# Stacked feed-forward, recurrent, convolution and attention blocks with residual normalisation

A Trainium2 kernel in Tile, and a series of changes to it. Each change is traced through the code, then its result is given.

The activations stay in SBUF as eight [128, 512] views `X` of one tile, and each stage adds its result to them. Weights are loaded by DMA and split into a high and a low F32R part, so `mm3` forms each product on TensorE as three matmuls that accumulate in PSUM tiles of kinds `m`, `o` and `t`. ScalarE and VectorE evacuate these tiles and compute norms, gates and softmax, with some adds on GpSimd. In `odd`, attention is woven first with the convolutions and then with the output products of acts 0 to 2; those products go to `PART`, and `evac` later adds to them the sums of acts 3 to 7, which `odd` forms for m below 3 and `finish` for the rest. The framework derives all semaphores from the tile accesses, and a pool slot passes on when the last access to its tile is done.

## The inputs

The reference program's inputs, by name, type and shape:

~~~text
x: float32 [1, 512, 1024]
norm_ffn1: float32 [1, 1024]
w_ffn1_gu: float32 [1, 1024, 5632]
w_ffn1_down: float32 [1, 2816, 1024]
norm_mix: float32 [1, 1024]
w_in: float32 [1, 1024, 7168]
conv_w: float32 [1, 4, 1024]
conv_b: float32 [1, 1024]
lru_w_gates: float32 [1, 2, 2, 16, 64, 64]
lru_b_gates: float32 [1, 2, 2, 1024]
lru_lambda: float32 [1, 2, 1024]
q_norm: float32 [1, 64]
k_norm: float32 [1, 64]
rel_pos_bias: float32 [1, 16, 15, 31]
w_out: float32 [1, 1024, 1024]
norm_ffn2: float32 [1, 1024]
w_ffn2_gu: float32 [1, 1024, 5632]
w_ffn2_down: float32 [1, 2816, 1024]
norm_g_2: float32 [2, 4, 1024]
rel_bias_2: float32 [32, 8]
w_in_even_2: float32 [1, 1024, 3072]
w_out_even_2: float32 [1, 1024, 1024]
w_sc_2: float32 [1, 3, 512]
w_in_odd_2: float32 [1, 1024, 2560]
w_out_odd_2: float32 [1, 1024, 1024]
w_cc_2: float32 [1, 31, 512]
b_cc_2: float32 [1, 512]
ln_cc_g_2: float32 [1, 512]
ln_cc_b_2: float32 [1, 512]
w_up_2: float32 [2, 1024, 5632]
w_ffn_conv_2: float32 [2, 3, 2816]
b_ffn_conv_2: float32 [2, 2816]
w_down_2: float32 [2, 2816, 1024]
~~~

## The kernel

This version passes the check below. Parts that the changes do not touch are left out, as marked.

~~~python
import math
from contextlib import ExitStack
import numpy as np
import concourse.bass as bass
import concourse.tile as tile
from concourse import mybir
F32 = mybir.dt.float32
F32R = mybir.dt.float32r
AF = mybir.ActivationFunctionType
ALU = mybir.AluOpType
PSUM = bass.MemoryType.PSUM
DRAM = bass.MemoryType.DRAM
P = 128
S = 512
D = 1024
KD = D // P
DFF = 2816
KF = DFF // P
EPS = 1e-6
NEG = -1.0e30
NH = 16
DH = 64
CAUSAL = [(0, n + 1) for n in range(4)]
GELU_C = math.sqrt(2.0 / math.pi)
WARM = 10
HALVES = (slice(0, S // 2), slice(S // 2, S))
WHOLE = slice(0, S)
class Split:
    def __init__(self, raw, lo):
        self.raw, self.lo, self.shape = raw, lo, raw.shape
    def __getitem__(self, i):
        return Split(self.raw[i], self.lo[i])
    def rearrange(self, *a, **kw):
        return Split(self.raw.rearrange(*a, **kw), self.lo.rearrange(*a, **kw))
class Net:
    def __init__(self, ctx, tc, ins):
        self.ctx, self.tc, self.nc, self.ins = ctx, tc, tc.nc, ins
        pool = lambda name, **kw: ctx.enter_context(tc.tile_pool(name=name, **kw))
# ... lines 39 to 56 left out
        self.V = self.cp.tile([P, n], F32, name="vecs")
        nc.sync.dma_start(self.V[:, 0:KD], ins["vecs"][:, 0:KD])
        self.XA = self.xp.tile([P, KD, S], F32, name="x")
        self.X = [self.XA[:, k, :] for k in range(KD)]
        self.ones = self.cp.tile([P, P], F32, name="ones")
        nc.vector.memset(self.ones, 1.0)
        self.epst = self.cp.tile([P, 1], F32, name="epst")
        nc.vector.memset(self.epst, EPS)
        self.ident = self.cp.tile([P, P], F32, name="ident")
# ... lines 66 to 70 left out
    def consts(self):
        self.nc.sync.dma_start(self.V[:, KD:], self.ins["vecs"][:, KD:])
        self.nc.sync.dma_start(self.ident, self.ins["ident"])
        self.spread = self.cp.tile([P, P], F32, name="spread")
        self.nc.vector.tensor_scalar(self.spread, self.ident, -0.5, None, ALU.mult)
    def psum(self, kind="m", bank=None):
        if kind == "o":
            self.turn = 1 - self.turn if bank is None else bank
            return self.ps[kind].tile([P, S], F32, name="pso", tag=f"o{self.turn}", bufs=1)
        return self.ps[kind].tile([P, S], F32, name=f"ps{kind}", tag=kind)
    def vec(self, name, i):
        o, n = VEC_OFF[name]
        return self.V[:, o + i : o + i + 1]
    def tmp(self, name="t", n=S, dt=F32):
        return self.tp.tile([P, n], dt, name=name, tag="t")
    def wload(self, src, alloc=None, cuts=None):
        nc = self.nc
        n = math.prod(src.shape[1:])
        src, second = (src.raw, src.lo) if isinstance(src, Split) else (src, None)
        raw = self.wp.tile([P, 1024], F32, name="raw", tag="raw", bufs=3)
        if cuts is None:
            dst = raw[:, :n]
            if len(src.shape) == 3:
                dst = dst.rearrange("p (m k) -> p m k", m=src.shape[1])
            nc.sync.dma_start(dst, src)
        if alloc is None:
            his = [self.wp.tile([P, 1024], F32R, name="whi", tag="whi", bufs=3)[:, :n]]
            los = [self.wp.tile([P, 1024], F32R, name="wlo", tag="wlo", bufs=3)[:, :n]]
        else:
            his, los = alloc()
        if cuts is not None:
            his, los = ([t[:, a:b] for a, b in zip((0,) + cuts, cuts)] for t in (his[0], los[0]))
        out, c0 = [], 0
        for hi, lo in zip(his, los):
            c = slice(c0, c0 + hi.shape[1])
            if cuts is not None:
                nc.sync.dma_start(raw[:, c], src[:, c])
                self.load_x(HALVES[0], c0 // P, c.stop // P)
            nc.scalar.copy(hi, raw[:, c])
            if second is not None:
                dst = lo
                if len(src.shape) == 3:
                    dst = dst.rearrange("p (m k) -> p m k", m=src.shape[1])
                nc.sync.dma_start(dst.bitcast(F32), second)
            else:
                nc.vector.tensor_tensor(out=lo, in0=raw[:, c], in1=hi.bitcast(F32), op=ALU.subtract)
            out += [(hi[:, f : f + P], lo[:, f : f + P]) for f in range(0, hi.shape[1], P)]
            c0 = c.stop
        return out
    def presplit(self, name):
        nc, src = self.nc, self.ins[name]
        lo = self.dp.tile(list(src.shape), F32, name=name + "_lo")
        self.ins[name] = Split(src, lo)
        for m in range(src.shape[0]):
            raw = self.wp.tile([P, 1024], F32, name="raw", tag="raw", bufs=3)
            nc.sync.dma_start(raw, src[m])
            low = raw.bitcast(F32R)
            for c in (slice(0, S), slice(S, 2 * S)):
                hi = self.tmp("hi", dt=F32R)
                nc.scalar.copy(hi, raw[:, c])
                nc.vector.tensor_tensor(out=low[:, c], in0=raw[:, c], in1=hi.bitcast(F32), op=ALU.subtract)
            nc.sync.dma_start(lo[m], raw)
            yield
    def split(self, pool, src, tag, name="sp", bufs=None, eng=None):
        nc = self.nc
        hi = pool.tile([P, S], F32R, name=name + "h", tag=tag, bufs=bufs)
        lo = pool.tile([P, S], F32R, name=name + "l", tag=tag, bufs=bufs)
        nc.scalar.copy(hi, src)
        (eng or nc.vector).tensor_tensor(out=lo, in0=src, in1=hi.bitcast(F32), op=ALU.subtract)
        return hi, lo
    def mm3(self, out, w, x, start, stop):
        nc = self.nc
        nc.tensor.matmul(out, w[0], x[0], start=start, stop=False)
        nc.tensor.matmul(out, w[1], x[0], start=False, stop=False)
        nc.tensor.matmul(out, w[0], x[1], start=False, stop=stop)
    def mmk(self, out, w, acts, ks, c, first, last):
        for k in ks:
            self.mm3(out, w[k - min(ks)], [a[:, c] for a in acts[k]], k == first, k == last)
    def proj(self, src, acts, kind="m", key=None):
        if key in self.ready:
            return self.ready.pop(key)
        ps = self.psum(kind)
        K = len(acts)
        for k0 in range(0, K, 8):
            ks = range(k0, min(K, k0 + 8))
            w = self.wload(src[:, k0 * P : ks.stop * P])
            ks = self.order or ks
            self.mmk(ps, w, acts, ks, WHOLE, ks[0] if self.order else 0, ks[-1] if self.order else K - 1)
        return ps
    def begin(self, tiles, allocs=(), before=lambda c: None, after=lambda: None, first=None):
        load = lambda: [
            self.wload(
                src, a, (2 * P, 4 * P, 8 * P) if first and i == 0 else None)
            for i, ((_, src), a) in enumerate(zip(tiles, [None] * 3 + list(allocs)))]
        w = None
        for c in HALVES:
            before(c)
            if w is None:
                w = load()
                if first:
                    first()
                ps = [self.psum(kind) for _, kind in zip(tiles, "momott")]
            else:
                after()
            for i in range(len(tiles)):
                self.mmk(ps[i][:, c], w[i], self.H, range(KD), c, 0, KD - 1)
        for (key, _), p in zip(tiles, ps):
            self.ready[key] = p
    def finish(self, src, acts, split, evac, after, pool=None, first=0):
        K = len(acts)
        n = KD - split
        for m in range(n):
            evac(m, self.proj(src[m], acts, "mo"[m % 2], key=("out", m)), WHOLE)
        if not split:
            return after(WHOLE)
        alloc = None
        if pool is not None:
            n1 = (K - first) * P
            alloc = lambda: [[pool.tile([P, n1], F32R, name=nm, tag="w", bufs=2 * split)] for nm in ("oh", "ol")]
        chunks = [range(k0, min(K, k0 + 8)) for k0 in range(first, K, 8)]
        load = lambda m: [self.wload(src[m][:, ks[0] * P : ks.stop * P], alloc) for ks in chunks]
        w = {m: load(m) for m in range(n, KD)} if pool is not None else {}
        i = 0
        for c in HALVES:
            ms = range(n, KD) if c.start == 0 else range(KD - 1, n - 1, -1)
            for m in ms:
                wm = w[m] if m in w else load(m)
                if m == KD - 1:
                    w[m] = wm
                ps = self.psum("mo"[i % 2])[:, 0 : S // 2]
                i += 1
                for ks, wc in zip([self.order] if self.order else chunks, wm):
                    self.mmk(ps, wc, acts, ks, c, ks[0] if self.order else first, ks[-1] if self.order else K - 1)
                evac(m, ps, c, m == ms[-1])
            after(c)
    def stat(self, t, c, first, of="x", direct=False):
        nc = self.nc
        if direct:
            sq = self.tp.tile([P, S // 2], F32, name="sq", tag="sq", bufs=2)
            for h in HALVES:
                if c.start <= h.start < c.stop:
                    nc.scalar.activation(sq, t[:, h], AF.Square)
                    self.sums(sq, h, c, of)
            return
        if first and c.start == 0:
            self.acc[of] = self.tp.tile([P, S], F32, name="acc", tag="acc", bufs=1)
        acc = self.acc[of]
        if first:
            nc.scalar.activation(acc[:, c], t[:, c], AF.Square)
        else:
            sq = self.tmp("sq")
            nc.scalar.activation(sq[:, c], t[:, c], AF.Square)
            nc.vector.tensor_tensor(out=acc[:, c], in0=acc[:, c], in1=sq[:, c], op=ALU.add)
    def stat2(self, ts, c):
        nc = self.nc
        sq = [self.tp.tile([P, S // 2], F32, name="sq", tag="sq", bufs=2) for _ in ts]
        for q, t in zip(sq, ts):
            nc.scalar.activation(q, t[:, c], AF.Square)
        nc.vector.tensor_tensor(out=sq[0], in0=sq[0], in1=sq[1], op=ALU.add)
        self.sums(sq[0], c, c, "x")
    def sums(self, sq, h, c, of):
        new = (of, c.start) not in self.st
        if new:
            self.st[of, c.start] = self.psum("t")
        st = self.st[of, c.start]
        for i, b in enumerate(range(h.start // P, h.stop // P)):
            self.nc.tensor.matmul(
                st[:, b : b + 1], sq[:, i * P : (i + 1) * P], self.ones[:, 0:1], start=new and i == 0, stop=True,
                skip_group_check=True)
    def rnorm(self, of, n, R, c):
        nc = self.nc
        if of in self.acc:
            self.sums(self.acc[of][:, c], c, c, of)
            if c.stop == S:
                del self.acc[of]
        st = self.st.pop((of, c.start))
        b0, b1 = c.start // P, c.stop // P
        T = lambda nm: self.tp.tile([P, 4], F32, name=nm, tag="sm", bufs=8)[:, b0:b1]
        v, u, r, y = T("v"), T("u"), T("r"), T("y")
        nc.vector.tensor_scalar(v, st[:, b0:b1], 1.0 / n, EPS, ALU.mult, ALU.add)
        nc.scalar.activation(u, st[:, b0:b1], AF.Sqrt, bias=self.epst, scale=1.0 / n)
        nc.vector.reciprocal(r, u)
        for b in range(b1 - b0):
            i = slice(b, b + 1)
            nc.vector.scalar_tensor_tensor(y[:, i], r[:, i], v[:, i], r[:, i], ALU.mult, ALU.mult)
        nc.vector.scalar_tensor_tensor(r, y, -3.0, r, ALU.add, ALU.mult)
        bc = self.psum("t")
        for b in range(b0, b1):
            nc.tensor.matmul(
                bc[:, b * P : (b + 1) * P], r[:, b - b0 : b - b0 + 1].to_broadcast([P, P]), self.spread,
                start=b == b0, stop=True, skip_group_check=True)
        if R is not None:
            nc.scalar.copy(R[:, c], bc[:, c])
        return bc
    def new_R(self):
        return self.tp.tile([P, S], F32, name="R", tag="R", bufs=2)
    def alloc_h(self):
        self.H = [[self.hp.tile([P, S], F32R, name=n, tag="h") for n in ("hh", "hl")] for _ in range(KD)]
    def h_scaled(self, spec, k, c):
        nc = self.nc
        g = self.vec(spec[1], spec[2] + k)
        hi, lo = self.H[k]
        nc.scalar.activation(hi[:, c], self.X[k][:, c], AF.Copy, scale=g)
        nc.vector.scalar_tensor_tensor(lo[:, c], self.X[k][:, c], g, hi[:, c].bitcast(F32), ALU.mult, ALU.subtract)
    def prep(self, spec, c):
        nc = self.nc
        if spec[0] == "end":
            return
        if spec[0] == "scaled":
            if c.start == 0:
                self.Rn = self.new_R()
            self.rnorm("x", D, self.Rn, c)
            self.R = self.Rn
            return
        R = self.rnorm("x", D, None, c)
        if c.start == 0:
            self.alloc_h()
        for k in range(KD):
            t = self.tmp("hf")
            nc.vector.scalar_tensor_tensor(
                t[:, c], self.X[k][:, c], self.vec(spec[1], spec[2] + k), R[:, c], ALU.mult, ALU.mult)
            hi, lo = self.H[k]
            nc.scalar.copy(hi[:, c], t[:, c])
            nc.vector.tensor_tensor(out=lo[:, c], in0=t[:, c], in1=hi[:, c].bitcast(F32), op=ALU.subtract)
    def load_x(self, c, k0=0, k1=KD):
        x = self.ins["x"].rearrange("k p s -> p k s")
        for k in range(k0, k1, 4):
            ks = slice(k, min(k1, k + 4))
            self.nc.sync.dma_start(self.XA[:, ks, c], x[:, ks, c])
    def first_prep(self, spec):
        for c in HALVES:
            self.load_x(c)
        self.alloc_h()
        for k in range(KD):
            self.h_scaled(spec, k, WHOLE)
        for k in range(KD):
            self.stat(self.X[k], WHOLE, k == 0)
    def updated(self, nxt, m, c, last=False):
        if nxt[0] == "end":
            return self.nc.sync.dma_start(self.out[m][:, c], self.X[m][:, c])
        if nxt[0] == "scaled":
            if m == 0 and c.start == 0:
                self.alloc_h()
            self.h_scaled(nxt, m, c)
        self.stat(self.X[m], c, m == 0, "x", last)
    def post(self, mix, gname, g0, nxt, c):
        nc = self.nc
        R = self.rnorm("mix", D, None, c)
        for k in range(KD):
            t = mix[k][:, c]
            nc.vector.scalar_tensor_tensor(t, t, self.vec(gname, g0 + k), R[:, c], ALU.mult, ALU.mult)
            eng = nc.gpsimd if nxt[0] == "end" and c.stop == S and k < 6 and k % 3 < 2 else nc.vector
            eng.tensor_tensor(out=self.X[k][:, c], in0=self.X[k][:, c], in1=t, op=ALU.add)
            if nxt[0] == "normed":
                if k % 2:
                    self.stat2(self.X[k - 1 : k + 1], c)
            elif nxt[0] == "scaled":
                if k == 0 and c.start == 0:
                    self.alloc_h()
                self.h_scaled(nxt, k, c)
            else:
                nc.sync.dma_start(self.out[k][:, c], self.X[k][:, c])
        if nxt[0] == "scaled":
            for k in range(0, KD, 2):
                self.stat2(self.X[k : k + 2], c)
    def first_begin(self, tiles, allocs):
        spec = PREP["f1"]
        def before(c):
            if c.start:
                self.load_x(c)
                scaled(c)
        def scaled(c):
            for k in range(KD):
                self.h_scaled(spec, k, c)
        def after():
            self.consts()
            for k in range(KD):
                self.stat(self.X[k], WHOLE, k == 0)
            self.prep(spec, WHOLE)
        self.alloc_h()
        self.begin(tiles, allocs, before, after, lambda: scaled(HALVES[0]))
    def ffn(self, up, down, nxt, conv=None, post=None, extra=None):
        nc, tc = self.nc, self.tc
        with tc.tile_pool(name="mida", bufs=KD) as sa, tc.tile_pool(name="mid", bufs=2 * KF - KD) as sp:
            with tc.tile_pool(name="ft", bufs=2) as fp:
                part = lambda nm: [sp.tile([P, S], F32R, name=nm, tag="s") for _ in range(2)]
# ... lines 357 to 363 left out
                R = self.R
                if conv is not None:
                    pads = [fp.tile([P, S + 2], F32, name=f"pad{i}", bufs=1) for i in range(2)]
# ... lines 367 to 370 left out
                for j in range(KF):
                    pg = self.proj(up[2 * j], h, "m", key=(up.tensor.name, 2 * j))
                    pu = self.proj(up[2 * j + 1], h, "o", key=(up.tensor.name, 2 * j + 1))
                    gp = fp.tile([P, S], F32, name="gp", tag="gp")
# ... lines 375 to 385 left out
                    md = fp.tile([P, S], F32, name="md", tag="md")
# ... lines 387 to 392 left out
            with tc.tile_pool(name="fm", bufs=KD) as mp:
                mix = {}
                def evac(m, ps, c, last=False):
                    if post is None:
                        t = self.tmp("dx")
                        nc.vector.scalar_tensor_tensor(t[:, c], ps, 0.5, R[:, c], ALU.mult, ALU.mult)
                        nc.vector.tensor_tensor(out=self.X[m][:, c], in0=self.X[m][:, c], in1=t[:, c], op=ALU.add)
                        self.updated(nxt, m, c, last)
                    else:
                        if m not in mix:
                            mix[m] = mp.tile([P, S], F32, name="mix", tag="mix")
                        nc.vector.tensor_tensor(out=mix[m][:, c], in0=ps, in1=R[:, c], op=ALU.mult)
                        self.stat(mix[m], c, m == 0, "mix", last)
                def after(c):
                    if post is not None:
                        self.post(mix, *post, nxt, c)
                    self.prep(nxt, c)
                self.finish(down, mids, 3 if nxt[0] == "normed" else 2, evac, after)
    def attention(self, ap, Q, K, V, blocks, step, logits, out, mask=None, lag=1, bank=None):
# ... lines 412 to 414 left out
        for t in range(len(todo) + lag + 1):
# ... lines 416 to 426 left out
            if lag <= t < len(todo) + lag:
# ... lines 428 to 430 left out
                if b == 0:
                    W.append([ap.tile([P, 3 * step + 4, P], F32R, name=f"p{i}", tag=f"p{i}", bufs=2) for i in "hl"])
# ... lines 433 to 456 left out
    def values(self, ap, v):
# ... lines 458 to 463 left out
        V = ap.tile([P, 4, 2, 2, DH], F32R, name="v", tag="v", bufs=2)
# ... lines 465 to 468 left out
    def some(gen, n):
        for _ in range(n):
            if next(gen, StopIteration) is StopIteration:
                return
            yield
    @staticmethod
    def chain(*gens):
        for g in gens:
            if g is not None:
                yield from g
    @staticmethod
    def weave(*gens):
        live = [[g, n, 0] for g, n in gens if g is not None and n]
        while any(i < n for _, n, i in live):
            e = min((e for e in live if e[2] < e[1]), key=lambda e: (e[2] + 0.5) / e[1])
            next(e[0], None)
            e[2] += 1
        for g, _, _ in live:
            for _ in g:
                pass
    def softmax(self, ap, bias):
        nc = self.nc
        def f(a, b, ps, n):
            l = ap.tile([P, n], F32, name="l", tag="l", bufs=2)
            m = ap.tile([P, 1], F32, name="m", tag="m", bufs=8)
            bb = bias(a, b)
            nc.vector.tensor_tensor_reduce(l, ps[:, :n], bb, -1.0, 3.0e38, ALU.add, ALU.min, m)
            den = ap.tile([P, 1], F32, name="den", tag="m", bufs=8)
            nc.scalar.activation(l, l, AF.Exp, bias=m, scale=-1.0, accum_out=den)
            rd = ap.tile([P, 1], F32, name="rd", tag="m", bufs=8)
# ... lines 499 to 502 left out
    def stack_q(self, ap, q, bufs):
        nc = self.nc
        Q = []
        for a in range(2):
            z, y = slice(a * DH, (a + 1) * DH), slice((1 - a) * DH, (2 - a) * DH)
            t = ap.tile([P, S], F32R, name="qs", tag="q", bufs=bufs)
# ... lines 509 to 512 left out
    def stack_k(self, ap, k, bufs, copy):
        nc = self.nc
        K = []
        for a in range(2):
            z, y = slice(a * DH, (a + 1) * DH), slice((1 - a) * DH, (2 - a) * DH)
            kh = ap.tile([P, S], F32R, name="kh", tag="k", bufs=bufs)
            kl = ap.tile([P, S], F32R, name="kl", tag="k", bufs=bufs)
# ... lines 520 to 525 left out
    def softplus_neg(self, pool, lam, n):
        nc = self.nc
        T = lambda nm: pool.tile([P, n], F32, name=nm)
# ... lines 529 to 547 left out
    def lru_conv(self, lp, pad, ps, m):
        nc = self.nc
        nc.scalar.copy(pad[:, 2 : S + 2], ps)
        xc = lp.tile([P, S], F32, name="xc", tag="xc", bufs=1)
# ... lines 552 to 556 left out
    def lru_gates(self, lp, d, m, xc, xs, gw, p2, m4, hb, th):
        nc = self.nc
        pr = []
        for g in range(2):
            ps = self.psum("m")
            self.mm3(ps, gw[2 * d + g], xs, True, True)
            t = th if g == 0 else lp.tile([P, S], F32, name="wx", tag="wx", bufs=2)
# ... lines 564 to 568 left out
        e1 = lp.tile([P, S], F32, name="e1", tag="e1", bufs=1)
# ... lines 570 to 572 left out
        nq = lp.tile([P, S], F32, name="nq", tag="nq", bufs=2)
# ... lines 574 to 579 left out
    def lru_scan(self, yp, st):
# ... lines 581 to 584 left out
        hs = yp.tile([P, S], F32, name="hs", tag="hs", bufs=KD)
# ... lines 586 to 600 left out
    def sigm2(self, ps):
        s = self.tmp("sg")
        self.nc.scalar.activation(s, ps, AF.Tanh, scale=0.5)
        return s
    def mixer1(self, nxt):
        nc, tc, ins = self.nc, self.tc, self.ins
        w_in = ins["w_in"]
        with ExitStack() as ctx:
            pool = lambda name, bufs: ctx.enter_context(tc.tile_pool(name=name, bufs=bufs))
            c1, yp = pool("m1c", 1), pool("m1y", KD)
            inner = ctx.enter_context(ExitStack())
            lp, ap = (inner.enter_context(tc.tile_pool(name=n, bufs=2)) for n in ("m1l", "m1a"))
# ... lines 613 to 616 left out
            part = lambda i: [flat(ap.tile([P, 10, P], F32R, name="b" + i, tag="p" + i, bufs=2))]
# ... lines 618 to 623 left out
            hb = c1.tile([P, bn], F32, name="hb")
            nc.vector.tensor_scalar(hb, self.V[:, bo : bo + bn], 0.5, None, ALU.mult)
            heads = c1.tile([P, 2], F32, name="heads")
            nc.sync.dma_start(heads, ins["heads"])
            t = self.wp.tile([P, 1024], F32, name="raw", tag="raw", bufs=3)
            nc.sync.dma_start(t[0:48], ins["sel"])
            sel = c1.tile([48, 1024], F32R, name="sel")
            nc.scalar.copy(sel, t[0:48])
            sp = c1.tile([48, P], F32R, name="ssp")
            nc.vector.memset(t[0:48, 0:P], 0.0)
            nc.scalar.copy(sp, t[0:48, 0:P])
            pad = c1.tile([P, S + 3], F32, name="xp")
            nc.gpsimd.memset(pad[:, 0:2], 0.0)
            nc.gpsimd.memset(pad[:, S + 2 : S + 3], 0.0)
            NR = 16
            roots = c1.tile([P, 2 * S + NR], F32, name="roots")
# ... lines 640 to 643 left out
            HS, YA, QK, VV = {}, {}, {}, {}
            def unit(m):
                if m < KD:
                    raws, sqs = [], []
                    def sums(w):
                        for b in range(4):
                            o = 8 * w + 2 * b
                            nc.tensor.matmul(
                                st[:, o : o + 2], sqs[w][:, b * P : (b + 1) * P], heads, start=o == 0, stop=True,
                                skip_group_check=True)
                    for w in range(2):
                        ps = self.proj(w_in[(2 + w) * KD + m], h, key=("qk"[w], m))
                        raw = ap.tile([P, S], F32, name="qr", tag="qr", bufs=3)
# ... lines 657 to 674 left out
                    v = ap.tile([P, S], F32, name="v", tag="qr", bufs=3)
# ... lines 676 to 682 left out
                    rs = c1.tile([P, NR], F32, name="rs", tag="rs", bufs=2)
# ... lines 684 to 711 left out
            def attend(m):
                bts = []
                for a in range(2):
                    bt = ap.tile([P, 896], F32, name="bt", tag="bt", bufs=2)
                    nc.sync.dma_start(bt, ins["rpb"][2 * m + a])
                    bts.append(bt)
                def bias(a, n):
                    return bts[a][:, off[n] : off[n] + P * (rng[n][1] - rng[n][0])]
                ya = yp.tile([P, S], F32, name="ya", tag="ya", bufs=2)
                YA[m] = ya
                def put(a, o, p):
                    z = slice(a * DH, (a + 1) * DH)
                    nc.scalar.copy(grid(ya)[z], line(o))
                    nc.vector.tensor_tensor(out=grid(ya)[z], in0=line(p), in1=grid(ya)[z], op=ALU.add)
                return self.attention(ap, *QK.pop(m), VV.pop(m), rng, 2, self.softmax(ap, bias), put)
            def merge(i, s):
                nc.vector.scalar_tensor_tensor(YA[i], s, 1.0, YA[i], ALU.add, ALU.mult)
                nc.vector.scalar_tensor_tensor(HS[i], HS[i], 0.5, YA[i], ALU.mult, ALU.add)
# ... lines 730 to 735 left out
            Y = [self.split(op, HS[m], "y", "y") for m in range(KD)]
            def evac(m, ps, c, last=False):
                nc.vector.scalar_tensor_tensor(self.X[m][:, c], ps, 0.5, self.X[m][:, c], ALU.mult, ALU.add)
                self.updated(nxt, m, c, last)
            self.finish(ins["w_out"], Y, 0, evac, lambda c: self.prep(nxt, c))
    def even(self, nxt):
        nc, tc, ins = self.nc, self.tc, self.ins
        with ExitStack() as ctx:
            pool = lambda name, bufs: ctx.enter_context(tc.tile_pool(name=name, bufs=bufs))
            yp, early = pool("ey", 8), pool("eye", 8)
            inner = ctx.enter_context(ExitStack())
            bp, c1, ap, lp = (inner.enter_context(tc.tile_pool(name=n, bufs=1)) for n in ("eb", "ec", "ea", "el"))
            NB = 640
            scr = self.dp.tile([8, NB], F32, name="scr")
            ta, tb = (ap.tile([P, 1024], F32, name="vb", tag="v", bufs=2) for _ in range(2))
            oh, rb, bv = ta[0:32, 0:NB], ta[0:32, NB : NB + 8], tb[0:8, 0:NB]
            for t, nm in ((oh, "onehot"), (rb, "rel_bias"), (bv, "lnc")):
                nc.sync.dma_start(t, ins[nm])
            for c in range(0, NB, 320):
                pb = self.psum("t")
                nc.tensor.matmul(pb[0:8, 0:320], rb, oh[:, c : c + 320], start=True, stop=True)
                nc.vector.tensor_tensor(
                    out=bv[:, c : c + 320], in0=pb[0:8, 0:320], in1=bv[:, c : c + 320], op=ALU.add)
# ... lines 759 to 761 left out
            part = lambda i: [flat(bp.tile([P, 13, P], F32R, name="b" + i, tag="p" + i, bufs=2))]
            self.begin(
                [(("q", 0), w_in[12]), (("k", 0), w_in[16]), (("v", 0), w_in[20]), (("c", 0), w_in[4]), (("x", 0), w_in[8])],
                [lambda: (part("h"), part("l"))] * 2)
            pads = [c1.tile([P, S + 2], F32, name=f"pe{i}") for i in range(2)]
            for t in pads:
                nc.gpsimd.memset(t[:, 0:2], 0.0)
            Y, QK, VV = {}, {}, {}
            def unit(m):
                q = self.stack_q(ap, self.proj(w_in[12 + m], h, key=("q", m)), 4)
                yield
                QK[m] = q, self.stack_k(ap, self.proj(w_in[16 + m], h, key=("k", m)), 8, nc.scalar.copy)
                yield
                ps = self.proj(w_in[20 + m], h, key=("v", m))
                v = self.tmp("v")
                nc.scalar.copy(v, ps)
                VV[m] = self.values(ap, v)
                yield
            def gated(ms):
                for m in ms:
                    pc = self.proj(w_in[4 + m], h, key=("c", m))
                    gc = lp.tile([P, S], F32, name="gc", tag="gc", bufs=1)
                    nc.scalar.copy(gc, pc)
                    yield
                    px = self.proj(w_in[8 + m], h, key=("x", m))
                    pad = pads[m % 2]
                    nc.vector.tensor_tensor(out=pad[:, 2:], in0=px, in1=gc, op=ALU.mult)
                    t = yp.tile([P, S], F32, name="cv", tag="y")
                    w = lambda i: self.vec("w_sc", i * 4 + m)
                    nc.scalar.activation(t, pad[:, 2:], AF.Copy, scale=w(2))
                    nc.vector.scalar_tensor_tensor(t, pad[:, 1 : S + 1], w(1), t, ALU.mult, ALU.add)
                    nc.vector.scalar_tensor_tensor(t, pad[:, 0:S], w(0), t, ALU.mult, ALU.add)
                    yield
                    pb = self.proj(w_in[m], h)
                    nc.vector.tensor_tensor(out=t, in0=pb, in1=t, op=ALU.mult)
                    Y[m] = t
                    yield
            def attend(m):
                bts = []
                for a in range(2):
                    bt = ap.tile([P, S], F32, name="bt", tag="bt", bufs=2)
                    base = scr[2 * m + a : 2 * m + a + 1, :]
                    nc.sync.dma_start(bt, bass.AP(tensor=base.tensor, offset=base.offset, ap=[[1, P], [1, S]]))
                    bts.append(bt)
                yb = yp.tile([P, S], F32, name="yb", tag="y")
                Y[4 + m] = yb
                def put(a, o, p):
                    z = slice(a * DH, (a + 1) * DH)
                    nc.scalar.copy(yb[z], o)
                    nc.vector.tensor_tensor(out=yb[z], in0=p, in1=yb[z], op=ALU.add)
                bias = lambda a, n: bts[a][:, 0 : P * (n + 1)][:, ::-1]
                return self.attention(bp, *QK.pop(m), VV.pop(m), CAUSAL, 3, self.softmax(ap, bias), put)
            extra = gated(range(4))
            YS = {}
            for m in range(5):
                if m > 1:
                    for k in list(Y):
                        if len(YS) < 4 and k not in YS and k < 4 + m - 1:
                            YS[k] = self.split(early, Y[k], "y", "y", eng=nc.vector)
                take = (2, 2, 2, 2, 4)[m]
                steps = self.chain(unit(m) if m < 4 else None, self.some(extra, take))
                self.weave((steps, 3 * (m < 4) + take), (attend(m - 1) if m > 0 else None, 10))
            inner.close()
            op = pool("eo", 2 * KD - 8)
            YS.update({k: self.split(op, Y[k], "y", "y") for k in range(KD) if k not in YS})
            self.order = list(YS)
            self.out_proj(yp, ins["w_out_even"], YS, 4, KD, nxt, pool("ew", 1))
            self.order = None
    def out_proj(self, yp, w, Y, split, g0, nxt, wpool, part=None, k0=0):
        nc = self.nc
        mix = {}
        def evac(m, ps, c, last=False):
            if m not in mix:
                mix[m] = yp.tile([P, S], F32, name="mix", tag="y")
            if part is None:
                nc.scalar.copy(mix[m][:, c], ps)
            else:
                nc.vector.tensor_tensor(out=mix[m][:, c], in0=ps, in1=part[m][:, c], op=ALU.add)
            self.stat(mix[m], c, m == 0, "mix", last)
        def after(c):
            self.post(mix, "norm_g", g0, nxt, c)
            self.prep(nxt, c)
        self.finish(w, Y, split, evac, after, wpool, k0)
    def odd(self, nxt):
        nc, tc, ins = self.nc, self.tc, self.ins
        with ExitStack() as ctx:
            pool = lambda name, bufs: ctx.enter_context(tc.tile_pool(name=name, bufs=bufs))
            yp, cp, kp = pool("oy", 8), pool("oyc", KD), pool("ok", 1)
            inner = ctx.enter_context(ExitStack())
            bp, c1, ap = (inner.enter_context(tc.tile_pool(name=n, bufs=1)) for n in ("ob", "oc", "oa"))
            h, w_in, w_out = self.H, ins["w_in_odd"], ins["w_out_odd"]
            flat = lambda t: t.rearrange("p k q -> p (k q)")[:, :1024]
            part = lambda i: [flat(bp.tile([P, 13, P], F32R, name="b" + i, tag="p" + i, bufs=2))]
            self.begin(
                [(("gate", 0), w_in[4]), (("a", 0), w_in[0]), (("q", 0), w_in[8]), (("k", 0), w_in[12]), (("v", 0), w_in[16])],
                [lambda: (part("h"), part("l"))] * 2)
            T = 31
            cm = self.tmp("cm")
            nc.sync.dma_start(cm[:, 0:P], ins["cmask"])
            mask = [c1.tile([P, P], F32R, name=f"mask{i}") for i in range(2)]
            for t, u in zip(mask, (self.ident, cm[:, 0:P])):
                nc.scalar.copy(t, u)
            zero = c1.tile([P, 1], F32, name="zero")
            nc.gpsimd.memset(zero, 0.0)
            pads = [c1.tile([P, S + T - 1], F32, name=f"po{i}") for i in range(2)]
            for t in pads:
                nc.gpsimd.memset(t[:, 0 : T - 1], 0.0)
            def stick(a, n, ps, w):
                f = ap.tile([P, S + 1], F32, name="f", tag="f", bufs=3)
                s = ps[:, :w]
                nc.gpsimd.memset(f[:, w : w + 1], 1.0)
                nc.scalar.activation(f[:, :w], s, AF.Sigmoid, scale=-1.0)
                nc.scalar.activation(s, s, AF.Sigmoid)
                r = f[:, :w][:, ::-1]
                nc.vector.tensor_tensor_scan(r, r, zero.to_broadcast([P, w]), 1.0, ALU.mult, ALU.add)
                nc.vector.tensor_tensor(out=f[:, :w], in0=s, in1=f[:, 1 : w + 1], op=ALU.mult)
                return f
            C, YD, QK, VV = {}, {}, {}, {}
            def unit(m):
                qk = self.stack_q(kp, self.proj(w_in[8 + m], h, key=("q", m)), 4)
                yield
                QK[m] = qk, self.stack_k(kp, self.proj(w_in[12 + m], h, key=("k", m)), 8, nc.scalar.copy)
                yield
                ps = self.proj(w_in[16 + m], h, key=("v", m))
                v = self.tmp("v")
                nc.scalar.copy(v, ps)
                VV[m] = self.values(ap, v)
                yield
            def gated(m):
                pg = self.proj(w_in[4 + m], h, key=("gate", m))
                C[m] = yp.tile([P, S], F32, name="cv", tag="y")
                nc.scalar.activation(C[m], pg, AF.Sigmoid)
                yield
                pa = self.proj(w_in[m], h, key=("a", m))
                nc.vector.tensor_tensor(out=pads[m % 2][:, T - 1 :], in0=pa, in1=C[m], op=ALU.mult)
                yield
            NT = 3
            def conv(m):
                t, pad = self.psum("o", 1), pads[m % 2]
                w = lambda i: self.vec("w_cc", i * 4 + m)
                nc.scalar.activation(C[m], pad[:, T - 1 :], AF.Identity, bias=self.vec("b_cc", m), scale=w(T - 1))
                for step in range(6):
                    for i in range(T - 1):
                        if i * 6 // (T - 1) != step:
                            continue
                        if (i + 1) * NT // (T - 1) > i * NT // (T - 1):
                            u = ap.tile([P, S], F32, name="tap", tag="tap", bufs=1)
                            nc.scalar.activation(u, pad[:, i : i + S], AF.Copy, scale=w(i))
                            nc.gpsimd.tensor_tensor(out=C[m], in0=C[m], in1=u, op=ALU.add)
                        elif i == 0:
                            nc.vector.tensor_scalar(t, pad[:, 0:S], w(0), None, ALU.mult)
                        else:
                            nc.vector.scalar_tensor_tensor(t, pad[:, i : i + S], w(i), t, ALU.mult, ALU.add)
                    if step == 5:
                        nc.vector.tensor_tensor(out=C[m], in0=t, in1=C[m], op=ALU.add)
                    yield
            def norm():
                yield
                yield
                mu = self.psum("t")
                for m in range(4):
                    nc.tensor.matmul(mu, self.ones, C[m], start=m == 0, stop=m == 3)
                yield
                mus = self.tmp("mus")
                nc.scalar.activation(mus, mu, AF.Copy, scale=1.0 / 512)
                for m in range(4):
                    nc.gpsimd.tensor_tensor(out=C[m], in0=C[m], in1=mus, op=ALU.subtract)
                    self.stat(C[m], WHOLE, m == 0, "ln")
                    yield
            def scaled():
                R = self.rnorm("ln", 512, None, WHOLE)
                for m in range(4):
                    nc.vector.scalar_tensor_tensor(C[m], C[m], self.vec("ln_g", m), R, ALU.mult, ALU.mult)
                    nc.scalar.activation(C[m], C[m], AF.Silu, bias=self.vec("ln_b", m))
                    YC.append(self.split(kp if m < 2 else op, C[m], "q" if m < 2 else "y", "y", 4))
            def outs():
                for k in range(3):
                    YS.append(self.split(cp, YD[k], "y", "y"))
                    yield
                for m in range(0, KD, 2):
                    w = self.wload(w_out[m : m + 2, :, : 3 * P].rearrange("m p k -> p m k"))
                    for i in range(2):
                        ps = self.psum("m")
                        self.mmk(ps, w[3 * i :], YS, range(3), WHOLE, 0, 2)
                        PART.append(kp.tile([P, S], F32, name="part", tag="k", bufs=8))
                        nc.scalar.copy(PART[-1], ps)
                        yield
            YC, YS, PART = [], [], []
            def attend(m):
                yb = yp.tile([P, S], F32, name="yd", tag="y")
                YD[m] = yb
                def put(a, o, p):
                    z = slice(a * DH, (a + 1) * DH)
                    u = self.tmp("yp")
                    nc.scalar.copy(u[z], p)
                    nc.scalar.copy(yb[z], o)
                    nc.gpsimd.tensor_tensor(out=yb[z], in0=yb[z], in1=u[z], op=ALU.add)
                return self.attention(bp, *QK.pop(m), VV.pop(m), CAUSAL, 3, stick, put, mask, 2, 0)
            for g in (gated(0), unit(0)):
                for _ in g:
                    pass
            convs = self.chain(*(conv(m) for m in range(4)))
            self.weave((self.chain(gated(1), unit(1)), 5), (attend(0), 11), (self.some(convs, 8), 8))
            self.weave((self.chain(gated(2), unit(2), gated(3)), 7), (attend(1), 11), (self.some(convs, 8), 8))
            self.weave((unit(3), 3), (attend(2), 11), (convs, 8))
            self.weave((attend(3), 11), (norm(), 8), (outs(), 11))
            inner.close()
            op, wpool = pool("oo", 1), pool("ow", 1)
            YS.append(self.split(cp, YD[3], "y", "y"))
            N = 3
            w = [self.wload(w_out[m][:, 3 * P :]) for m in range(N)]
            ps = [self.psum(kind) for kind in "mmo"]
            for m in range(N):
                self.mmk(ps[m], w[m], YS, range(3, 4), WHOLE, 3, None)
            scaled()
            acts = YS + YC
            for m in range(N):
                self.mmk(ps[m], w[m][1:], acts, range(4, KD), WHOLE, None, KD - 1)
                self.ready["out", m] = ps[m]
            self.out_proj(yp, w_out, acts, KD - N, 5 * KD, nxt, wpool, PART, 3)
STAGES = ("f1", "m1", "f2", "e", "f3", "o", "f4")
PREP = {
    "f1": ("scaled", "norm_ffn1", 0),
    "m1": ("normed", "norm_mix", 0),
    "f2": ("scaled", "norm_ffn2", 0),
    "e": ("normed", "norm_g", 0),
    "f3": ("scaled", "norm_g", 2 * KD),
    "o": ("normed", "norm_g", 4 * KD),
    "f4": ("scaled", "norm_g", 6 * KD),
}
def build(tc, ins, out, stages=STAGES):
    with ExitStack() as ctx:
        n = Net(ctx, tc, ins)
        n.out = out
        n.early = stages[0] != "f1"
# ... lines 997 to 1020 left out
VEC_OFF = {}
def _cols(v):
    v = np.asarray(v, np.float32)
    return v.reshape(-1, P).T
def _mk(w):
    w = np.asarray(w)
    K, M = w.shape[0] // P, w.shape[1] // P
    return np.ascontiguousarray(w.reshape(K, P, M, P).transpose(2, 1, 0, 3).reshape(M, P, K * P))
def _mk2(w):
    a = _mk(w)
    n = a.shape[0] // 2
    return np.ascontiguousarray(np.stack([a[:n], a[n:]], 1).reshape(a.shape))
# ... lines 1033 to 1043 left out
def _rpb(r):
    r = np.asarray(r)
    full = np.full((16, 15, 96), NEG, np.float32)
    full[:, :, 33:64] = r
    inner = np.full((16, 15, 96), NEG, np.float32)
    inner[:, :, 40:56] = r[:, :, 7:23]
    out = np.empty((16, 8, 16, 896), np.float32)
    for i in range(16):
        a = 48 - 16 - i
        mid = inner[:, :, a : a + 48]
        own = np.full((16, 15, 16), NEG, np.float32)
        own[:] = full[:, :, 48 - i : 64 - i]
        first = mid[:, :, 16:48].copy()
        last = mid[:, :, 0:32].copy()
        if i < 8:
            first[:, :, 0:16], first[:, :, 16:32] = own, NEG
        if i > 8:
            last[:, :, 16:32], last[:, :, 0:16] = own, NEG
# ... lines 1062 to 1070 left out
def layout(x, norm_ffn1, w_ffn1_gu, w_ffn1_down, norm_mix, w_in, conv_w, conv_b, lru_w_gates, lru_b_gates,
# ... lines 1072 to 1074 left out
    A = np.asarray
# ... lines 1076 to 1078 left out
    tile2 = lambda v: np.tile(A(v).reshape(-1), 2)[:, None]
# ... lines 1080 to 1122 left out
def kernel(**inputs):
# ... lines 1124 to 1127 left out
    ins = {
        n: nc.dram_tensor(n, v.shape, mybir.dt.from_np(v.dtype), kind="ExternalInput").ap() for n, v in arrays.items()
    }
    out = nc.dram_tensor("out_0", (KD, P, S), F32, kind="ExternalOutput").ap()
# ... lines 1132 to 1136 left out
~~~

## The check

Each version is built for the chip and then run in the instruction-level simulator with its race detector on. The run must end, and the outputs must be finite and agree with the reference within bounds. A version can fail by a data race (a PSUM bank conflict among them), a semaphore race, a deadlock, NaN or inf, wrong values, a read of memory that it has not written, or a refusal by the build. The simulator fills memory that was never written with NaN and refuses most reads of bytes that still belong to an earlier tile. Tile gives a tile its slot at its first write; tiles of one tag take their slots in the order in which the code first writes them, while other ready work may be reordered; a deadlock over slots is found when the kernel is built.

## Change 1, to the kernel above

~~~diff
--- before.py
+++ after.py
@@ -200,7 +200,7 @@
                 ps = self.psum("mo"[i % 2])[:, 0 : S // 2]
                 i += 1
                 for ks, wc in zip([self.order] if self.order else chunks, wm):
-                    self.mmk(ps, wc, acts, ks, c, ks[0] if self.order else first, ks[-1] if self.order else K - 1)
+                    self.mmk(ps, wc, acts, ks, c, ks[0] if self.order else 0, ks[-1] if self.order else K - 1)
                 evac(m, ps, c, m == ms[-1])
             after(c)
     def stat(self, t, c, first, of="x", direct=False):
~~~

In `finish`, the k index that carries the start flag of a split output tile becomes 0 in place of `first` wherever `self.order` is unset. Two things are to be checked: whether the first matmul into each `ps` carries `start=True` when `chunks` begins at `first` = 3 in `odd`, and whether the start index still equals the first k issued for the calls from `ffn` and `even`.

`odd` calls `out_proj` with `split` = `KD - N` = 5 and `k0` = 3, so `chunks` is the single `range(3, 8)`. `mmk` passes `k == first` as `start` and now compares k = 3 to 7 with 0. All 15 matmuls into each `ps` go out with `start=False`.

`ffn` passes no `first`, so its start index was 0 already and is the first k issued. `even` sets `self.order` and takes `ks[0]`. Only `odd` is hit.

The `ps` of i = 1 takes the `o` tag that `ps[2]` did not take. Its `bufs=1` bank was filled by an earlier `pso` tile. The k = 3 matmuls into it need only `YS[3]` and weights, so they are ready while the `m` tiles `ps[0]` and `ps[1]` still wait for `YC`. The PSUM page of the Trainium skill states that a matmul without the first flag adds where the written bit is set. The first matmul therefore reads bytes that belong to the older tile, which the simulator refuses; a chip would add stale sums.

Verdict: it reads memory that it has not written, or goes out of bounds.

Result: the version read memory that it had not written, or went out of bounds.

~~~text
RuntimeError: Attempt to read data for psum tensor pso_18224 (id: 704) accessed memory that's potentially conflicting with
  - pso_18009 (line 79, 
~~~

## Change 2, to the kernel above

~~~diff
--- before.py
+++ after.py
@@ -185,9 +185,8 @@
             return after(WHOLE)
         alloc = None
         if pool is not None:
-            n1 = (K - first) * P
-            alloc = lambda: [[pool.tile([P, n1], F32R, name=nm, tag="w", bufs=2 * split)] for nm in ("oh", "ol")]
-        chunks = [range(k0, min(K, k0 + 8)) for k0 in range(first, K, 8)]
+            alloc = lambda: [[pool.tile([P, 1024], F32R, name=nm, tag="w", bufs=2 * split)] for nm in ("oh", "ol")]
+        chunks = [range(k0, min(K, k0 + 8)) for k0 in range(0, K, 8)]
         load = lambda m: [self.wload(src[m][:, ks[0] * P : ks.stop * P], alloc) for ks in chunks]
         w = {m: load(m) for m in range(n, KD)} if pool is not None else {}
         i = 0
~~~

In `finish`, `chunks` now begins at 0 instead of `first`, and the preloaded weight tiles of tag `w` are always 1024 columns wide. Two things are to be checked: whether the products of `acts` 0 to 2 reach `mix` exactly once, given `part` and the start at k == `first`, and whether the ten wider tiles of pool `ow` fit in SBUF beside the pools open then.

For `odd`, `first` is still 3 and `mmk` uses it as the k of the start flag, while `chunks` is now `range(0, 8)`. Into each `ps` the nine matmuls of k = 0, 1 and 2 go out with `start=False`; k = 3 then overwrites the same 256 columns. The products of acts 0 to 2 survive only in `part`, which `evac` adds once.

The ten `w` tiles grow from 640 to 1024 columns, 25 to 40 KiB a partition, after `inner.close()` has returned `ob`, whose four `p` tiles held 26 KiB. The width does not decide.

The matmul at k = 0 does. The `ps` of i = 1 lies in a `bufs=1` bank of kind `o` that an earlier `pso` tile filled. `YS[0]` is ready while the `m` tiles `ps[0]` and `ps[1]` still wait for `YC`, so this tile can start first. Its first matmul accumulates, and so reads bytes of the earlier tile. The simulator refuses that read. On a chip k = 3 discards the sum, so only the simulator's rule is broken.

Verdict: it reads memory that it has not written, or goes out of bounds.

Result: the version read memory that it had not written, or went out of bounds.

~~~text
RuntimeError: Attempt to read data for psum tensor pso_18233 (id: 704) accessed memory that's potentially conflicting with
  - pso_18009 (line 79, 
~~~

## Change 3, to the kernel above

~~~diff
--- before.py
+++ after.py
@@ -833,15 +833,12 @@
         def evac(m, ps, c, last=False):
             if m not in mix:
                 mix[m] = yp.tile([P, S], F32, name="mix", tag="y")
-            if part is None:
-                nc.scalar.copy(mix[m][:, c], ps)
-            else:
-                nc.vector.tensor_tensor(out=mix[m][:, c], in0=ps, in1=part[m][:, c], op=ALU.add)
+            nc.scalar.copy(mix[m][:, c], ps)
             self.stat(mix[m], c, m == 0, "mix", last)
         def after(c):
             self.post(mix, "norm_g", g0, nxt, c)
             self.prep(nxt, c)
-        self.finish(w, Y, split, evac, after, wpool, k0)
+        self.finish(w, Y, split, evac, after, wpool)
     def odd(self, nxt):
         nc, tc, ins = self.nc, self.tc, self.ins
         with ExitStack() as ctx:
~~~

In `out_proj`, `evac` now always copies `ps` into `mix` without adding `part`, and `finish` is called without `k0`, so its `chunks` begin at 0. Two things are to be checked: whether the wider `w` tiles of pool `ow` fit in SBUF for `odd`, and whether the sums stored under `self.ready["out", m]` for m below `N` contain the products of `acts` 0 to 2.

With `first` = 0, n1 is 8 * 128 = 1024, so the ten `w` tiles of `ow` take 40 KiB a partition in place of 25. `inner.close()` has by then returned `ob`, `oc` and `oa`, and `ob` alone held four `p` tiles of 6.5 KiB. `chunks` is `range(0, 8)` with the start at k = 0, so each `ps` for m = 3 to 7 sums all eight acts, and a plain copy into `mix` is right there.

For m below `N` the sums are made in `odd`, not in `finish`. The weights are `w_out[m][:, 3 * P :]`, and `mmk` runs over `range(3, 4)` and `range(4, KD)`: five acts of eight. `proj` pops these tiles from `self.ready`, and `evac` copies them. The products of acts 0 to 2 lie only in `PART[m]`, which no line reads any more.

So `mix[0]` to `mix[2]`, 384 of the 1024 channels, lack three of eight terms. `stat` also takes their squares into the norm that scales all eight tiles, and `post` adds the wrong result to `X`.

Verdict: it gives wrong values.

Result: the version gave wrong values.

~~~text
output 0 (1, 512, 1024): relative error 5.635e-02 (under 2e-2 is asked for); farthest at (0, 102, 236): -50.79152297973633 for -81.13227081298828
~~~

## Change 4, to the kernel above

~~~diff
--- before.py
+++ after.py
@@ -928,12 +928,19 @@
                     nc.gpsimd.tensor_tensor(out=C[m], in0=C[m], in1=mus, op=ALU.subtract)
                     self.stat(C[m], WHOLE, m == 0, "ln")
                     yield
-            def scaled():
                 R = self.rnorm("ln", 512, None, WHOLE)
                 for m in range(4):
                     nc.vector.scalar_tensor_tensor(C[m], C[m], self.vec("ln_g", m), R, ALU.mult, ALU.mult)
+                for m in range(4):
                     nc.scalar.activation(C[m], C[m], AF.Silu, bias=self.vec("ln_b", m))
-                    YC.append(self.split(kp if m < 2 else op, C[m], "q" if m < 2 else "y", "y", 4))
+                yield
+                for m in range(4):
+                    hi = kp.tile([P, S], F32R, name="yh", tag="q", bufs=4)
+                    lo = C[m].bitcast(F32R)
+                    nc.scalar.copy(hi, C[m])
+                    nc.vector.tensor_tensor(out=lo, in0=C[m], in1=hi.bitcast(F32), op=ALU.subtract)
+                    YC.append((hi, lo))
+                    yield
             def outs():
                 for k in range(3):
                     YS.append(self.split(cp, YD[k], "y", "y"))
@@ -964,16 +971,15 @@
             self.weave((self.chain(gated(1), unit(1)), 5), (attend(0), 11), (self.some(convs, 8), 8))
             self.weave((self.chain(gated(2), unit(2), gated(3)), 7), (attend(1), 11), (self.some(convs, 8), 8))
             self.weave((unit(3), 3), (attend(2), 11), (convs, 8))
-            self.weave((attend(3), 11), (norm(), 8), (outs(), 11))
+            self.weave((attend(3), 11), (norm(), 13), (outs(), 11))
             inner.close()
-            op, wpool = pool("oo", 1), pool("ow", 1)
+            wpool = pool("ow", 1)
             YS.append(self.split(cp, YD[3], "y", "y"))
             N = 3
             w = [self.wload(w_out[m][:, 3 * P :]) for m in range(N)]
             ps = [self.psum(kind) for kind in "mmo"]
             for m in range(N):
                 self.mmk(ps[m], w[m], YS, range(3, 4), WHOLE, 3, None)
-            scaled()
             acts = YS + YC
             for m in range(N):
                 self.mmk(ps[m], w[m][1:], acts, range(4, KD), WHOLE, None, KD - 1)
~~~

The work of `scaled` moves into `norm`, woven with `attend(3)`; every `hi` takes tag `q` of `kp`, and `lo` is written over `C[m]`. Two things are to be checked: whether the `hi` tiles get slots that `attend(3)` has finished reading as `Q`, and whether tag `y` of `yp` has slots for every `mix` tile while `C` stays live as `lo`.

Tag `q` of `ok` has 4 slots, and `stack_q` writes two per `unit`. `attend(2)` ran in the weave before, so its two slots go to the first two `hi` tiles. The other two wait for the last reads of `Q` in `attend(3)`, which takes `QK`, `VV` and `mask` and nothing that `norm` writes. That wait ends.

Tag `y` of `oy` has 8 slots, filled by `C[0]` to `C[3]` and `YD[0]` to `YD[3]`. Splitting `YD` into `cp` frees four, which `mix[0]` to `mix[3]` take. Each `C[m]` is now the `lo` that every matmul with k = 4 to 7 reads, so it stays, and `mix[4]` finds 4 + 4 slots held.

`mix[0]` to `mix[3]` end with `post` of the second half, which needs `mix[4]`. `C` ends with the second half's matmuls. That half opens at i = 5 with an `o` tile; the tags alternate, so it needs the single slot of i = 1. That slot holds the sums of m = 4, whose evacuation waits for `mix[4]`. The circle is closed.

Verdict: it deadlocks.

Result: the version deadlocked.

~~~text
DeadlockException: Deadlock detected!
Tile mix_18233 (needed by I-18234, InstTensorTensor from kernel.py::839) is waiting for a slot of tag 'y' of pool 'oy' (bufs=8); all of that tag's slots are held by cv_16515, cv_16595, cv_16987, cv_17331, mix_18152, mix_18156, mix_18161, mix_18212.
Tile raw_18998 (needed by I-18999, InstDMACopy from kernel.py::95) is waiting for a slot of tag 'raw' (without tag= or offset=, a tile's tag is its name) of pool 'wts' (bufs=3); all of that tag's slots are held by raw_18633, raw_18643, raw_18653.
Tile pso_18410 (needed by I-18411, InstMatmult from kernel.py::143) is waiting for a slot of tag 'o0' of pool 'pso' (bufs=1); all of that tag's slots are held by pso_18217.
[cut]
~~~

## Change 5, to the kernel above

~~~diff
--- before.py
+++ after.py
@@ -185,9 +185,8 @@
             return after(WHOLE)
         alloc = None
         if pool is not None:
-            n1 = (K - first) * P
-            alloc = lambda: [[pool.tile([P, n1], F32R, name=nm, tag="w", bufs=2 * split)] for nm in ("oh", "ol")]
-        chunks = [range(k0, min(K, k0 + 8)) for k0 in range(first, K, 8)]
+            alloc = lambda: [[pool.tile([P, 1024], F32R, name=nm, tag="w", bufs=2 * split)] for nm in ("oh", "ol")]
+        chunks = [range(k0, min(K, k0 + 8)) for k0 in range(0, K, 8)]
         load = lambda m: [self.wload(src[m][:, ks[0] * P : ks.stop * P], alloc) for ks in chunks]
         w = {m: load(m) for m in range(n, KD)} if pool is not None else {}
         i = 0
@@ -200,7 +199,7 @@
                 ps = self.psum("mo"[i % 2])[:, 0 : S // 2]
                 i += 1
                 for ks, wc in zip([self.order] if self.order else chunks, wm):
-                    self.mmk(ps, wc, acts, ks, c, ks[0] if self.order else first, ks[-1] if self.order else K - 1)
+                    self.mmk(ps, wc, acts, ks, c, ks[0] if self.order else 0, ks[-1] if self.order else K - 1)
                 evac(m, ps, c, m == ms[-1])
             after(c)
     def stat(self, t, c, first, of="x", direct=False):
@@ -832,7 +831,7 @@
         mix = {}
         def evac(m, ps, c, last=False):
             if m not in mix:
-                mix[m] = yp.tile([P, S], F32, name="mix", tag="y")
+                mix[m] = part[m] if part else yp.tile([P, S], F32, name="mix", tag="y")
             if part is None:
                 nc.scalar.copy(mix[m][:, c], ps)
             else:
@@ -846,9 +845,11 @@
         nc, tc, ins = self.nc, self.tc, self.ins
         with ExitStack() as ctx:
             pool = lambda name, bufs: ctx.enter_context(tc.tile_pool(name=name, bufs=bufs))
-            yp, cp, kp = pool("oy", 8), pool("oyc", KD), pool("ok", 1)
+            yp, cp, kp = pool("oy", 8), pool("oyc", KD + 1), pool("ok", 1)
             inner = ctx.enter_context(ExitStack())
             bp, c1, ap = (inner.enter_context(tc.tile_pool(name=n, bufs=1)) for n in ("ob", "oc", "oa"))
+            taps = inner.enter_context(ExitStack())
+            vp = taps.enter_context(tc.tile_pool(name="ov", bufs=1))
             h, w_in, w_out = self.H, ins["w_in_odd"], ins["w_out_odd"]
             flat = lambda t: t.rearrange("p k q -> p (k q)")[:, :1024]
             part = lambda i: [flat(bp.tile([P, 13, P], F32R, name="b" + i, tag="p" + i, bufs=2))]
@@ -863,7 +864,7 @@
                 nc.scalar.copy(t, u)
             zero = c1.tile([P, 1], F32, name="zero")
             nc.gpsimd.memset(zero, 0.0)
-            pads = [c1.tile([P, S + T - 1], F32, name=f"po{i}") for i in range(2)]
+            pads = [vp.tile([P, S + T - 1], F32, name=f"po{i}") for i in range(2)]
             for t in pads:
                 nc.gpsimd.memset(t[:, 0 : T - 1], 0.0)
             def stick(a, n, ps, w):
@@ -905,7 +906,7 @@
                         if i * 6 // (T - 1) != step:
                             continue
                         if (i + 1) * NT // (T - 1) > i * NT // (T - 1):
-                            u = ap.tile([P, S], F32, name="tap", tag="tap", bufs=1)
+                            u = vp.tile([P, S], F32, name="tap", tag="tap", bufs=1)
                             nc.scalar.activation(u, pad[:, i : i + S], AF.Copy, scale=w(i))
                             nc.gpsimd.tensor_tensor(out=C[m], in0=C[m], in1=u, op=ALU.add)
                         elif i == 0:
@@ -928,12 +929,19 @@
                     nc.gpsimd.tensor_tensor(out=C[m], in0=C[m], in1=mus, op=ALU.subtract)
                     self.stat(C[m], WHOLE, m == 0, "ln")
                     yield
-            def scaled():
                 R = self.rnorm("ln", 512, None, WHOLE)
                 for m in range(4):
                     nc.vector.scalar_tensor_tensor(C[m], C[m], self.vec("ln_g", m), R, ALU.mult, ALU.mult)
+                for m in range(4):
                     nc.scalar.activation(C[m], C[m], AF.Silu, bias=self.vec("ln_b", m))
-                    YC.append(self.split(kp if m < 2 else op, C[m], "q" if m < 2 else "y", "y", 4))
+                yield
+                for m in range(4):
+                    hi = kp.tile([P, S], F32R, name="yh", tag="q", bufs=4)
+                    lo = (lp if m < 3 else cp).tile([P, S], F32R, name="yl", tag="y")
+                    nc.scalar.copy(hi, C[m])
+                    nc.vector.tensor_tensor(out=lo, in0=C[m], in1=hi.bitcast(F32), op=ALU.subtract)
+                    YC.append((hi, lo))
+                    yield
             def outs():
                 for k in range(3):
                     YS.append(self.split(cp, YD[k], "y", "y"))
@@ -964,16 +972,17 @@
             self.weave((self.chain(gated(1), unit(1)), 5), (attend(0), 11), (self.some(convs, 8), 8))
             self.weave((self.chain(gated(2), unit(2), gated(3)), 7), (attend(1), 11), (self.some(convs, 8), 8))
             self.weave((unit(3), 3), (attend(2), 11), (convs, 8))
-            self.weave((attend(3), 11), (norm(), 8), (outs(), 11))
+            taps.close()
+            lp = ctx.enter_context(tc.tile_pool(name="ol", bufs=3, side="right"))
+            self.weave((attend(3), 11), (norm(), 13), (outs(), 11))
             inner.close()
-            op, wpool = pool("oo", 1), pool("ow", 1)
+            wpool = pool("ow", 1)
             YS.append(self.split(cp, YD[3], "y", "y"))
             N = 3
             w = [self.wload(w_out[m][:, 3 * P :]) for m in range(N)]
             ps = [self.psum(kind) for kind in "mmo"]
             for m in range(N):
                 self.mmk(ps[m], w[m], YS, range(3, 4), WHOLE, 3, None)
-            scaled()
             acts = YS + YC
             for m in range(N):
                 self.mmk(ps[m], w[m][1:], acts, range(4, KD), WHOLE, None, KD - 1)
~~~

`scaled` is folded into `norm` with new pools for `lo`, pads and taps, `mix` reuses the `part` tiles, and `finish` loads and accumulates from k = 0. Two things are to be checked: whether `cp` and `lp` have a slot for every tile of tag `y` live through `finish`, and whether the products of `acts` 0 to 2 enter each `mix[m]` exactly once.

`cp` has `KD + 1` = 9 slots of tag `y`: four `YS` pairs take 8 and the `lo` of m = 3 takes the ninth. `lp` has 3 slots for the `lo` of m = 0 to 2, and the four `hi` tiles take the 4 slots of tag `q` in `kp`. All fit through `finish`. `mix` reuses the eight `PART` tiles of tag `k`, so `oy` is asked for no more slots.

`outs` writes into `PART[m]` the products of acts 0 to 2 for every m from 0 to 7, and `evac` adds `part[m]` to `ps` for every m. For m below `N`, `ps[m]` holds k = 3 to 7, so the sum has each act once.

For m = 3 to 7 `finish` still receives 3 as `first`, but `chunks` is `range(0, 8)` and the start is at k = 0. Each `ps` holds all eight acts, and `evac` then adds acts 0 to 2 again. Five of eight `mix` tiles count three acts twice. `stat` feeds them to the norm of all eight, and `X` receives wrong values.

Verdict: it gives wrong values.

Result: the version gave wrong values.

~~~text
output 0 (1, 512, 1024): relative error 6.366e-02 (under 2e-2 is asked for); farthest at (0, 35, 618): 139.42514038085938 for 114.13501739501953
~~~

## Change 6, to the kernel above

~~~diff
--- before.py
+++ after.py
@@ -846,9 +846,11 @@
         nc, tc, ins = self.nc, self.tc, self.ins
         with ExitStack() as ctx:
             pool = lambda name, bufs: ctx.enter_context(tc.tile_pool(name=name, bufs=bufs))
-            yp, cp, kp = pool("oy", 8), pool("oyc", KD), pool("ok", 1)
+            yp, cp, kp = pool("oy", 8), pool("oyc", KD + 1), pool("ok", 1)
             inner = ctx.enter_context(ExitStack())
             bp, c1, ap = (inner.enter_context(tc.tile_pool(name=n, bufs=1)) for n in ("ob", "oc", "oa"))
+            taps = inner.enter_context(ExitStack())
+            vp = taps.enter_context(tc.tile_pool(name="ov", bufs=1))
             h, w_in, w_out = self.H, ins["w_in_odd"], ins["w_out_odd"]
             flat = lambda t: t.rearrange("p k q -> p (k q)")[:, :1024]
             part = lambda i: [flat(bp.tile([P, 13, P], F32R, name="b" + i, tag="p" + i, bufs=2))]
@@ -928,12 +930,20 @@
                     nc.gpsimd.tensor_tensor(out=C[m], in0=C[m], in1=mus, op=ALU.subtract)
                     self.stat(C[m], WHOLE, m == 0, "ln")
                     yield
-            def scaled():
                 R = self.rnorm("ln", 512, None, WHOLE)
                 for m in range(4):
                     nc.vector.scalar_tensor_tensor(C[m], C[m], self.vec("ln_g", m), R, ALU.mult, ALU.mult)
+                for m in range(4):
                     nc.scalar.activation(C[m], C[m], AF.Silu, bias=self.vec("ln_b", m))
-                    YC.append(self.split(kp if m < 2 else op, C[m], "q" if m < 2 else "y", "y", 4))
+                yield
+                for m in range(4):
+                    hi = kp.tile([P, S], F32R, name="yh", tag="q", bufs=4) if m < 2 else cp.tile(
+                        [P, S], F32R, name="yh", tag="y")
+                    lo = C[m].bitcast(F32R)
+                    nc.scalar.copy(hi, C[m])
+                    nc.vector.tensor_tensor(out=lo, in0=C[m], in1=hi.bitcast(F32), op=ALU.subtract)
+                    YC.append((hi, lo))
+                    yield
             def outs():
                 for k in range(3):
                     YS.append(self.split(cp, YD[k], "y", "y"))
@@ -964,16 +974,15 @@
             self.weave((self.chain(gated(1), unit(1)), 5), (attend(0), 11), (self.some(convs, 8), 8))
             self.weave((self.chain(gated(2), unit(2), gated(3)), 7), (attend(1), 11), (self.some(convs, 8), 8))
             self.weave((unit(3), 3), (attend(2), 11), (convs, 8))
-            self.weave((attend(3), 11), (norm(), 8), (outs(), 11))
+            self.weave((attend(3), 11), (norm(), 13), (outs(), 11))
             inner.close()
-            op, wpool = pool("oo", 1), pool("ow", 1)
+            wpool = pool("ow", 1)
             YS.append(self.split(cp, YD[3], "y", "y"))
             N = 3
             w = [self.wload(w_out[m][:, 3 * P :]) for m in range(N)]
             ps = [self.psum(kind) for kind in "mmo"]
             for m in range(N):
                 self.mmk(ps[m], w[m], YS, range(3, 4), WHOLE, 3, None)
-            scaled()
             acts = YS + YC
             for m in range(N):
                 self.mmk(ps[m], w[m][1:], acts, range(4, KD), WHOLE, None, KD - 1)
~~~

`scaled` is folded into `norm`, `lo` overwrites `C[m]`, two `hi` tiles move to `cp`, which grows to `KD + 1` slots, and an unused pool `ov` is opened. Two things are to be checked: whether `cp` has a slot for all four `YS` pairs and both `hi` tiles together, and whether `yp` can hold every `mix` tile while `C` remains live as `lo`.

Tag `y` of `cp` sees ten tiles for 9 slots: three `YS` pairs, the two `hi` tiles, then the pair of `YS[3]`. `outs` is the last reader of `YS[0]` to `YS[2]`, since the later matmuls use `range(3, 4)`, `range(4, KD)` and `chunks` from `first` = 3. Those six slots return without `YS[3]`, so the tenth tile gets one. The empty pool `ov` takes part in nothing.

In `oy` the 8 slots of tag `y` hold `C` and `YD`, four each. The splits of `YD` release four, and `mix[0]` to `mix[3]` take them. `lo = C[m].bitcast(F32R)` keeps all four `C` tiles live for every matmul with k = 4 to 7 in both halves. `mix[4]` therefore waits on 8 held slots.

The four `mix` tiles are freed by the second half's `post`, which reads `mix[4]`. The `C` tiles are freed by the second half's matmuls, whose first tile, i = 5, needs the one-slot `o` tag of i = 1. That tile holds m = 4 and is drained only into `mix[4]`. Neither group can be freed, and the build finds a deadlock.

Verdict: it deadlocks.

Result: the version deadlocked.

~~~text
DeadlockException: Deadlock detected!
Tile mix_18237 (needed by I-18238, InstTensorTensor from kernel.py::839) is waiting for a slot of tag 'y' of pool 'oy' (bufs=8); all of that tag's slots are held by cv_16518, cv_16598, cv_16990, cv_17334, mix_18156, mix_18160, mix_18165, mix_18216.
Tile raw_19002 (needed by I-19003, InstDMACopy from kernel.py::95) is waiting for a slot of tag 'raw' (without tag= or offset=, a tile's tag is its name) of pool 'wts' (bufs=3); all of that tag's slots are held by raw_18637, raw_18647, raw_18657.
Tile pso_18414 (needed by I-18415, InstMatmult from kernel.py::143) is waiting for a slot of tag 'o0' of pool 'pso' (bufs=1); all of that tag's slots are held by pso_18221.
[cut]
~~~
